# A change to a kernel

A Trainium2 kernel in raw Bass. Each change is traced through the code before it is run; then its result is given, and at the end why.

## The inputs

From the reference program:

~~~python
D_MODEL = 1024
BATCH = 1
SEQ = 256
DEPTH = 2
DEC_BATCH = 8
DEC_SEQ = 1
PAST_LEN = 2048
PAGE_SIZE = 128
N_META = 16
NH_M = 4
DH_M = 128
W_M = NH_M * DH_M
MLSTM_CHUNK = 128
C_CONV = 512
CONV_W = 31
H_A = 8
KV_A = 2
DH_A = 64
ROT_DIM = DH_A // 4
ROPE_THETA = 500000.0
WINDOW = 128
ATTN_BLOCK = WINDOW
D_FF = 2816
FFN_CONV_W = 3
IN_SIZES = (W_M, W_M, W_M, NH_M, NH_M, W_M, C_CONV, C_CONV, H_A * DH_A, KV_A * DH_A, KV_A * DH_A, 3 * D_MODEL)
IN_COLS = sum(IN_SIZES)
RMS_EPS = 1e-6
LN_EPS = 1e-5
kernel_name = "hybrid_mlstm_conformer_swa_step"
_drawn_inputs = setup_inputs
def setup_inputs(seed: int = 0) -> dict:
    key = jax.random.key(seed)
    ks = list(jax.random.split(key, 40))
    def nrm(shape, scale):
        return scale * jax.random.normal(ks.pop(), shape, jnp.float32)
    wb = min(WINDOW, PAST_LEN)
    d = {}
    d['x_prompt'] = nrm((BATCH, SEQ, D_MODEL), 1.0)
    d['x_sample'] = nrm((DEC_BATCH, DEC_SEQ, D_MODEL), 1.0)
    d['state_mlstm_c'] = nrm((DEPTH, DEC_BATCH, NH_M, DH_M, DH_M), 0.05)
    d['state_mlstm_n'] = nrm((DEPTH, DEC_BATCH, NH_M, DH_M), 0.1)
    d['state_mlstm_m'] = nrm((DEPTH, DEC_BATCH, NH_M), 1.0)
    d['state_conv'] = nrm((DEPTH, DEC_BATCH, CONV_W - 1, C_CONV), 0.5)
    d['cache_swa_k'] = nrm((DEPTH, DEC_BATCH, wb, KV_A, DH_A), 1.0)
    d['cache_swa_v'] = nrm((DEPTH, DEC_BATCH, wb, KV_A, DH_A), 1.0)
    d['state_ffn_conv'] = nrm((DEPTH, DEC_BATCH, FFN_CONV_W - 1, D_FF), 1.0)
    d['meta_tokens'] = nrm((N_META, D_MODEL), 1.0)
    d['norm1_g'] = 1.0 + nrm((DEPTH, D_MODEL), 0.02)
    d['w_in'] = nrm((DEPTH, D_MODEL, IN_COLS), D_MODEL ** -0.5)
    d['b_igate'] = nrm((DEPTH, NH_M), 0.1)
    d['b_fgate'] = 3.0 + nrm((DEPTH, NH_M), 0.5)
    d['w_mlstm_out'] = nrm((DEPTH, W_M, D_MODEL), W_M ** -0.5)
    d['w_dconv'] = nrm((DEPTH, CONV_W, C_CONV), CONV_W ** -0.5)
    d['b_dconv'] = nrm((DEPTH, C_CONV), 0.02)
    d['ln_conv_g'] = 1.0 + nrm((DEPTH, C_CONV), 0.02)
    d['ln_conv_b'] = nrm((DEPTH, C_CONV), 0.02)
    d['w_conv_out'] = nrm((DEPTH, C_CONV, D_MODEL), C_CONV ** -0.5)
    d['attn_sinks'] = nrm((DEPTH, H_A), 0.5)
    d['w_attn_out'] = nrm((DEPTH, H_A * DH_A, D_MODEL), (H_A * DH_A) ** -0.5)
    d['b_merge'] = nrm((DEPTH, 3 * D_MODEL), 0.02)
    d['w_out'] = nrm((DEPTH, D_MODEL, D_MODEL), D_MODEL ** -0.5)
    d['norm2_g'] = 1.0 + nrm((DEPTH, D_MODEL), 0.02)
    d['w_ffn_gate'] = nrm((DEPTH, D_MODEL, D_FF), D_MODEL ** -0.5)
    d['w_ffn_up'] = nrm((DEPTH, D_MODEL, D_FF), D_MODEL ** -0.5)
    d['w_ffn_conv'] = nrm((DEPTH, FFN_CONV_W, D_FF), FFN_CONV_W ** -0.5)
    d['b_ffn_conv'] = nrm((DEPTH, D_FF), 0.02)
    d['w_ffn_down'] = nrm((DEPTH, D_FF, D_MODEL), D_FF ** -0.5)
    d['final_norm_g'] = 1.0 + nrm((D_MODEL,), 0.02)
    return d
def setup_inputs(seed=0):
    import zlib
    import numpy as np
    out = dict(_drawn_inputs(seed))
    spreads = {}
    factors = {'attn_sinks': 5.553, 'b_merge': 3.838, 'final_norm_g': 2.797}
    for name, (base, spread) in spreads.items():
        noise = np.random.default_rng([zlib.crc32(name.encode()), seed]).standard_normal(out[name].shape)
        drawn = base * np.exp(spread * noise) if base else spread * noise
        out[name] = __import__('jax').numpy.asarray(drawn.astype(out[name].dtype))
    for name, factor in factors.items():
        out[name] = (out[name] * factor).astype(out[name].dtype)
    return out
~~~

## The kernel

This version passes the check below. Parts that the changes do not touch are left out, as marked.

~~~python
from contextlib import ExitStack
import numpy as np
import concourse.bass as bass
from concourse import mybir
F32 = mybir.dt.float32
F32R = mybir.dt.float32r
ALU = mybir.AluOpType
ACT = mybir.ActivationFunctionType
AX = mybir.AxisListType
P = 128
D_MODEL = 1024
SEQ = 256
DEPTH = 2
NS = 8
PAST_LEN = 2048
N_META = 16
NH_M = 4
# ... lines 18 to 33 left out
NP = N_META + SEQ
T = NP + NS
KD = D_MODEL // P
KC = C_CONV // P
KF = D_FF // P
BLOCKS = [(0, 128), (128, 128), (256, 16)]
# ... lines 40 to 45 left out
GLU_B = GLU_A + C_CONV
Q_A = GLU_B + C_CONV
# ... lines 48 to 54 stand in the diff
for _name, _w in CONST_WIDTHS:
    CONST_AT[_name] = (_at, _at + _w)
# ... lines 57 to 70 left out
def constants():
    c = np.zeros((P, CONST_COLS), np.float32)
    def part(name):
        a, b = CONST_AT[name]
        return c[:, a:b]
# ... lines 76 to 81 left out
    part("cos")[:] = 1.0
    for head in range(2):
        base = head * DH_A
        part("cos")[base:base + half] = np.cos(ang)
        part("cos")[base + half:base + ROT_DIM] = np.cos(ang)
        part("sin")[base:base + half] = -np.sin(ang)
        part("sin")[base + half:base + ROT_DIM] = np.sin(ang)
        for i in range(half):
            part("rot")[base + i, base + half + i] = 1.0
            part("rot")[base + half + i, base + i] = 1.0
    q = np.arange(P)[:, None]
    k = np.arange(P)[None, :]
    part("amask")[:, :P] = np.where(k >= q, 0.0, -MASKED)
# ... lines 95 to 101 stand in the diff
        g, jb = divmod(r, R_A * NS)
        part("half")[r, g * DH_A:(g + 1) * DH_A] = 1.0
        part("eye32")[r, jb] = 1.0
    for b in range(NS):
        part("eye32")[2 * R_A * NS + b, b] = 1.0
# ... lines 107 to 157 left out
RAW_THROUGH = []
for _n in range(N_PIECES):
# ... lines 160 to 165 stand in the diff
TAPS_AT = [BUSY.get(n, 4) if CONV_FROM <= n < CONV_TO else 0 for n in range(N_PIECES)]
assert sum(TAPS_AT) >= KC * CONV_W
# ... lines 168 to 192 left out
Y_BLOCKS = [(N_META, P), (N_META + P, P), (NP, NS)]
def program(nc, ins, outs):
# ... lines 195 to 198 left out
    with ExitStack() as ctx:
        def sb(name, shape, dt=F32):
            return ctx.enter_context(nc.sbuf_tensor(name, shape, dt))
        w_at = (nc.sbuf_base + 31) // 32 * 32
        w_raw = [sb(f"w_raw{i}", [P, 1024]) for i in range(SLOTS)]
        w_lo = [nc.alloc_sbuf_tensor_at(f"w_lo{i}", [P, 1024], F32R, offset=w_at + 4096 * i) for i in range(SLOTS)]
        w_hi = [sb(f"w_hi{i}", [P, 1024], F32R) for i in range(SLOTS)]
        x = sb("x", [P, KD, T])
# ... lines 207 to 218 stand in the diff
        sb("arena", [P, arena_floats])
        def at(name, shape, offset_floats, dt=F32):
            size = int(np.prod(shape[1:]))
            assert offset_floats + size <= arena_floats, (name, offset_floats, size)
            zone[name] = (offset_floats, offset_floats + size)
            return nc.alloc_sbuf_tensor_at(name, shape, dt, offset=arena_at + 4 * offset_floats)
        TK = KC * T
# ... lines 226 to 232 left out
        conv_lo = at("conv_lo", [P, KC, T], o + TK, F32R)
        sig_b = at("sig_b", [P, KC, T], o)
        conv_total = at("conv_total", [P, 2, T], o)
        conv_sq = at("conv_sq", [P, KC, T], o + TK)
        o += 2 * TK
        merged = at("merged", [P, KD, T], o)
        x_squares = at("x_squares", [P, KD, T], o)
        u_pad = at("u_pad", [P, KC, HIST + NP], o)
# ... lines 241 to 246 stand in the diff
        ffn_end = o
        act_hi = at("act_hi", [P, KF, T], 0, F32R)
# ... lines 249 to 252 left out
        qa_t = at("qa_t", [P, R_A, T], o); o += TK
# ... lines 254 to 256 left out
        att_hi = at("att_hi", [P, R_A, T], o, F32R); o += TK
        cache_v_rows = at("cache_v_rows", [P, NS, P], o); o += NS * P
        key_t = at("key_t", [P, NS, P], o)
        att_lo = at("att_lo", [P, R_A, T], o, F32R); o += TK
# ... lines 261 to 275 left out
        kv_rows = at("kv_rows", [P, 4 * P], zone["probs_t"][0])
        o = zone["va_rows"][0]
# ... lines 278 to 285 left out
        conv_raw = at("conv_raw", [120, NS, P], o); o += TK
        qm_t = at("qm_t", [P, NH_M, T], o); o += TK
        vm_t = at("vm_t", [P, NH_M, T], o)
        num_all = at("num_all", [P, NH_M, T], o); o += TK
        o_sig = at("o_sig", [P, NH_M, T], o); o += TK
# ... lines 291 to 297 stand in the diff
        a_row = at("a_row", [4, NP], o + T + NP)
        wt_row = at("wt_row", [4, NP], o + T + 2 * NP); o += TK
# ... lines 300 to 306 left out
        assert o <= zone["cache_k_rows"][0]
        n_rows = at("n_rows", [36, P], zone["km_rows"][0])
        conv_std = at("conv_std", [P, 2, T], zone["km_rows"][0] + P)
        o = zone["o_sig"][0]
# ... lines 311 to 331 left out
        work = [ctx.enter_context(nc.psum_tensor(f"work{i}", [P, 512], F32)) for i in range(5)]
        tile_banks = ps_tile + work[2:5]
        def con(name, rows=P):
            a, b = CONST_AT[name]
            return const[0:rows, a:b]
# ... lines 337 to 340 left out
        def sem(name, per_layer, before=0):
            s = ctx.enter_context(nc.semaphore(name))
            counts[name] = (per_layer, before)
            return s
        def value(name, l, k):
            per_layer, before = counts[name]
            return l * per_layer + before + k
# ... lines 348 to 354 left out
        conv_in = sem("conv_in", 16)
        keys_in = sem("keys_in", 16)
# ... lines 357 to 362 stand in the diff
        stored = sem("stored", 16 * STORES)
        y_stored = sem("y_stored", 0, 64)
# ... lines 365 to 382 left out
        dw_spread = sem("dw_spread", 1)
# ... lines 384 to 400 left out
        hist_ready = sem("hist_ready", 3)
        keys_ready = sem("keys_ready", 2)
# ... lines 403 to 408 stand in the diff
        unit_exp = sem("unit_exp", 30)
        pt_ready = sem("pt_ready", PT_THROUGH[-1])
# ... lines 411 to 418 left out
        masks_ready = sem("masks_ready", 0)
# ... lines 420 to 439 left out
        tap_done = sem("tap_done", KC * CONV_W)
        hist_sum = sem("hist_sum", 5)
# ... lines 442 to 447 stand in the diff
        s_out = sem("s_out", 2)
        s_lo = sem("s_lo", 1)
# ... lines 450 to 480 left out
        ident, ones = con("ident"), con("ones")
        def units_of(u):
            blk, pair = UNITS[u]
            q0, nq = BLOCKS[blk]
            k0 = max(0, q0 - WINDOW)
            nk = q0 + nq - k0
            return blk, pair, q0, nq, k0, nk
# ... lines 488 to 494 stand in the diff
            whole = slot[:, 0:nk * ncol].rearrange("p (k n) -> p k n", k=nk)
            if kind in W_COLS:
# ... lines 497 to 511 left out
            if kind == "down":
                rows = w_ffn_down[l, k0 * P:(k0 + nk) * P, i * ncol:(i + 1) * ncol]
# ... lines 514 to 517 left out
        def _(sp):
# ... lines 519 to 524 left out
            for l in range(DEPTH):
# ... lines 526 to 528 left out
                def load_vectors():
# ... lines 530 to 544 left out
                    sp.dma_start(ffn_raw[:, 0:2, :], hist[0:2 * P].rearrange("(i p) c -> p i c", p=P)).then_inc(ffn_in, 16)
                    sp.dma_start(ffn_raw[0:NS * 2 * KF - 2 * P, 2, :], hist[2 * P:NS * 2 * KF]).then_inc(ffn_in, 16)
                def load_states():
# ... lines 548 to 551 left out
                    with nc.allow_non_contiguous_dma(reason="a few words"):
# ... lines 553 to 555 left out
                        sp.dma_start(sink_b, attn_sinks[l].rearrange("(a h) -> a h", a=1).to_broadcast([P, H_A])).then_inc(tiny_in, 16)
                        sp.dma_start(sink_s, attn_sinks[l].rearrange("(h a c) -> h a c", a=1, c=1)
                                     .to_broadcast([H_A, NS, 1])).then_inc(tiny_in, 16)
# ... lines 559 to 580 left out
                def store_kv():
                    sp.wait_ge(kv_ready, value("kv_ready", l, 1))
                    sp.dma_start(p_k[l, 0].rearrange("t g d -> t (g d)"), kv_rows[:, 0:P]).then_inc(kv_stored, 16)
# ... lines 584 to 589 stand in the diff
                        sp.dma_start(p_m[l].rearrange("a h -> h a"), m_row[:, NP - 1:NP]).then_inc(stored, 16)
                        sp.dma_start(s_m[l].rearrange("b h -> h b"), m_row[:, NP:T]).then_inc(stored, 16)
# ... lines 592 to 605 left out
                def stores_done():
                    sp.wait_ge(conv_stored, value("conv_stored", l, 32))
                    sp.wait_ge(c_stored[0], value("c_stored0", l, 32))
                    sp.wait_ge(c_stored[1], value("c_stored1", l, 32))
# ... lines 610 to 615 stand in the diff
                         90: [shift_windows], 132: [store_ffn], N_PIECES - 2: [stores_done]}
                for n in range(N_PIECES):
# ... lines 618 to 624 left out
            for half in range(2):
                cols = slice(half * 512, (half + 1) * 512)
# ... lines 627 to 632 left out
        def _(pe):
            mm, turn = nc.tensor.matmul, nc.tensor.transpose
# ... lines 635 to 653 left out
            for l in range(DEPTH):
                def turn_norm():
                    pe.wait_ge(norm_in, value("norm_in", l, 16))
                    mm(work[1][:, 0:KD], vec_raw[0:KD, 0, :], ident[0:KD, 0:KD], start=True, stop=True).then_inc(vec_turned, 1)
# ... lines 658 to 751 left out
                def rotate():
# ... lines 753 to 755 left out
                    for i, bank in enumerate((0, 3, 4, 1, 2)):
# ... lines 757 to 759 left out
                        mm(work[bank][:, 0:T], con("rot"), src, start=True, stop=True).then_inc(rotated, 1)
                def move_f():
                    pe.wait_ge(took_dve, value("took_dve", l, DVE_NO["if", 0] + 1))
                    pe.wait_ge(rope_sin, value("rope_sin", l, 1))
                    mm(work[0][0:64, 0:T], con("sel_f", 8), if_rows[:, :], start=True, stop=True).then_inc(f_moved, 1)
                def turn_kv():
# ... lines 766 to 770 left out
                    turn(work[3][0:NS, 3 * P:4 * P], va_t[:, NP:T], ident).then_inc(kv_turned, 1)
# ... lines 772 to 785 left out
                def turn_sample_scores():
                    pe.wait_ge(s_keys_ready, value("s_keys_ready", l, 1))
                    mm(work[2][0:64, 0:P], s_keys[:, :], ident, start=True, stop=True).then_inc(s_turned, 1)
                def turn_sample_probs():
                    pe.wait_ge(s_self, value("s_self", l, 1))
                    mm(work[1][:, P:P + 64], s_rows[:, 0:P], ident[0:64, 0:64], start=True, stop=True)
                    mm(work[1][:, P + 64:P + 96], con("half", 64), p_self[:, :], start=True, stop=True).then_inc(s_turned, 1)
# ... lines 793 to 801 left out
                def score_unit(u):
                    blk, pair, q0, nq, k0, nk = units_of(u)
                    if u == 0:
                        pe.wait_ge(s_out, value("s_out", l, 2))
                        pe.wait_ge(row_step, value("row_step", l, 1))
# ... lines 807 to 812 left out
                def turn_probs(u):
                    blk, pair, q0, nq, k0, nk = units_of(u)
# ... lines 815 to 827 left out
                def values_unit(u):
                    blk, pair, q0, nq, k0, nk = units_of(u)
# ... lines 830 to 832 left out
                    elif pair == 0:
                        pe.wait_ge(att_lo_ready, value("att_lo_ready", l, blk))
# ... lines 835 to 842 left out
                def turn_ml(i):
                    t0, n = BLOCKS[i]
# ... lines 845 to 853 left out
                    for h in range(NH_M):
                        turn(work[bk][0:n, h * P:(h + 1) * P], km_t[:, h, t0:t0 + n], ident)
                    for h in range(NH_M):
                        m = turn(work[bv][0:n, h * P:(h + 1) * P], vm_t[:, h, t0:t0 + n], ident)
                    m.then_inc(ml_turned, 1)
                def turn_a_wt():
                    pe.wait_ge(dw_ready, value("dw_ready", l, 2))
                    pe.wait_ge(att_lo_ready, value("att_lo_ready", l, 3))
                    for i, (t0, n) in enumerate(BLOCKS):
# ... lines 863 to 872 stand in the diff
                    pe.wait_ge(ml_rows_ready, value("ml_rows_ready", l, 2))
                    pe.wait_ge(v_padded, value("v_padded", l, 1))
                    for h in range(NH_M):
                        turn(work[2][0:STACK, h * P:(h + 1) * P], dk_pad[:, h, :, :].rearrange("p r b -> p (r b)")[:, 0:STACK], ident)
                    for h in range(NH_M):
                        m = turn(work[3][0:STACK, h * P:(h + 1) * P], v_pad[:, h, :, :].rearrange("p r b -> p (r b)")[:, 0:STACK], ident)
                    m.then_inc(sk_turned, 1)
                def outer(i):
# ... lines 881 to 886 left out
                    mm(work[3][:, 0:512], dk_stack[:, h * P:(h + 1) * P],
                       vd[:, 4 * half:4 * half + 4, :].rearrange("p b v -> p (b v)"), start=True, stop=True).then_inc(outer_done, 1)
                def nums_sample(h):
# ... lines 890 to 892 left out
                    for b in range(NS):
                        m = mm(work[4][:, T + h * NS + b:T + h * NS + b + 1], c_head[h % 2][:, b, :], qm_t[:, h, NP + b:NP + b + 1],
                               start=True, stop=True)
                    m.then_inc(nums_done, 1)
                def score_ml(h):
                    if h == 0:
                        pe.wait_ge(km_rows_ready, value("km_rows_ready", l, 3))
# ... lines 900 to 911 stand in the diff
                def nums_prompt(h):
                    pe.wait_ge(ml_p_ready, value("ml_p_ready", l, 2 * h + 2))
# ... lines 914 to 920 left out
                    v = [vm_rows[0:ns, blk, h, 0:P] for blk, ns, _, _, _ in SOURCES]
                    v_one = [vm_rows[0:ns, blk, h, :] for blk, ns, _, _, _ in SOURCES]
                    k = [km_rows[0:ns, blk, h * P:(h + 1) * P] for blk, ns, _, _, _ in SOURCES]
                    for blk, ns, t0, nt, c in SOURCES:
                        mm(work[2][:, t0:NP], v[blk], decay_d[0:ns, c:c + nt], start=(blk == 0), stop=(blk == 2))
                    for blk, ns, t0, nt, c in SOURCES:
                        m = mm(work[2][:, NP:NP + P + 1], k[blk], v_one[blk], start=(blk == 0), stop=(blk == 2),
                               skip_group_check=True)
                    m.then_inc(num_done, 1)
                    rows = slice(32 * h, 32 * h + 32)
# ... lines 931 to 934 left out
                def sum_conv():
                    pe.wait_ge(ml_p_ready, value("ml_p_ready", l, 8))
                    pe.wait_ge(conv_added, value("conv_added", l, 3))
                    mm(work[0][:, 0:T], ones[:, 0:P], conv_total[:, 0, :], start=True, stop=True).then_inc(ln_summed, 1)
                def sum_conv_squares():
                    pe.wait_ge(conv_added, value("conv_added", l, 6))
                    pe.wait_ge(dots_inv, value("dots_inv", l, 1))
                    mm(work[1][:, 0:T], ones[:, 0:P], conv_total[:, 1, :], start=True, stop=True).then_inc(ln_summed, 1)
                def spread_m():
                    pe.wait_ge(ml_p_ready, value("ml_p_ready", l, 8))
                    pe.wait_ge(dw_ready, value("dw_ready", l, 3))
                    mm(work[1][:, 0:T], con("sel32", 4), if_rows[0:4, :], start=True, stop=True).then_inc(m_spread, 1)
                def turn_n():
                    pe.wait_ge(n_kept, value("n_kept", l, 4))
                    pe.wait_ge(c_new, value("c_new", l, 8))
                    mm(work[3][0:36, 0:P], n_all, ident, start=True, stop=True).then_inc(n_turned, 1)
# ... lines 951 to 1029 left out
            for j in range(6):
                half, i = divmod(j, 3)
                t0, n = Y_BLOCKS[i]
# ... lines 1033 to 1046 left out
        def _(act):
            go = nc.scalar.activation
            def root_mean(w_sum, n, eps, src, dst, signal):
                act.wait_ge(*w_sum)
                go(dst, src, ACT.Sqrt, bias=eps, scale=1.0 / n).then_inc(signal, 1)
# ... lines 1052 to 1055 left out
            go(mask_r[:, 0:P], ident, ACT.Copy).then_inc(masks_ready, 1)
# ... lines 1057 to 1060 left out
            for l in range(DEPTH):
                def split_hi(n):
                    act.wait_ge(raw_in[n % SLOTS], value(f"raw_in{n % SLOTS}", l, RAW_THROUGH[n]))
                    r, h, _ = split_views(n, 0, PIECES[n][2])
                    go(h, r, ACT.Copy).then_inc(w_hi_ready, 1)
                def first_norm():
                    root_mean((squares_summed, value("squares_summed", l, 0)), D_MODEL, RMS_EPS, work[0][:, 0:T], rms[:, :], rms_ready)
                    act.wait_ge(vec_turned, value("vec_turned", l, 1))
                    go(vec[:, 0:KD], work[1][:, 0:KD], ACT.Copy).then_inc(vec_ready, 1)
                    split_hi(2)
                    for c in range(KD):
                        act.wait_ge(h_ready, value("h_ready", l, c + 1))
                        go(h_hi[:, c, :], h_full[:, c, :], ACT.Copy).then_inc(h_hi_ready, 1)
                def second_norm_hi(c):
                    f = first_token(l, "out")
                    act.wait_ge(took_dve, value("took_dve", l, DVE_NO["out", c] + 1))
                    go(xg_hi[:, c, f:T], x[:, c, f:T], ACT.Copy, scale=vcol("norm2", c)).then_inc(h_hi_ready, 1)
                def take(tile):
                    kind, t = tile
                    f = first_token(l, kind)
                    if kind == "gate":
# ... lines 1082 to 1084 left out
                        go(last_gates[:, :, t], gate_raw[:, t % 2, T - 10:T], ACT.Copy).then_inc(last_gate_kept, 1)
                        go(gate_buf[:, t % 4, f:T], gate_raw[:, t % 2, f:T], ACT.Identity, bias=vcol("b_ffn", t),
                           scale=vcol("w_ffn", 2 * KF + t)).then_inc(gate_first, 1)
# ... lines 1088 to 1111 left out
                def take_vectors():
                    act.wait_ge(vec_turned, value("vec_turned", l, 2))
                    go(vec[:, KD:VEC_COLS], work[1][:, KD:VEC_COLS], ACT.Copy).then_inc(vec_ready, 1)
                    act.wait_ge(vec_turned, value("vec_turned", l, 3))
                    go(ffn_hist[:, :], work[2][:, 0:NS * 2 * KF], ACT.Copy).then_inc(vec_ready, 1)
                def take_history():
                    for half in range(2):
                        act.wait_ge(conv_turned, value("conv_turned", l, half + 1))
                        go(u_hist[:, 4 * half:4 * half + 4, :, :].rearrange("p b t c -> p (b t c)"), work[3 + half][:, 0:480],
                           ACT.Copy).then_inc(hist_ready, 1)
                def take_conv_rows():
                    act.wait_ge(conv_turned, value("conv_turned", l, 3))
                    go(conv_rows[:, :], work[0][0:HIST, :], ACT.Copy)
                    go(conv_rows_s[:, :], work[3][0:NS, :], ACT.Copy).then_inc(hist_ready, 1)
# ... lines 1126 to 1130 left out
                def take_kv():
                    act.wait_ge(kv_turned, value("kv_turned", l, 1))
                    go(kv_rows[:, 0:2 * P], work[3][:, 0:2 * P], ACT.Copy)
                    go(kv_rows[0:NS, 2 * P:4 * P], work[3][0:NS, 2 * P:4 * P], ACT.Copy).then_inc(kv_ready, 1)
                    act.wait_ge(kv_turned, value("kv_turned", l, 2))
                    go(va_rows[:, 0:2, :].rearrange("p i d -> p (i d)"), work[4][:, 0:2 * P], ACT.Copy)
                    go(va_rows[0:N_META, 2, :], work[4][0:N_META, 2 * P:3 * P], ACT.Copy).then_inc(kv_ready, 1)
                def log_forget():
# ... lines 1139 to 1141 left out
                    go(lf_row[:, :], lf_row[:, :], ACT.Exp, scale=-1.0).then_inc(log_step, 1)
# ... lines 1143 to 1145 left out
                def weights_ml():
                    act.wait_ge(row_step, value("row_step", l, 10))
# ... lines 1148 to 1153 stand in the diff
                    go(s_keys[:, 32:64], work[2][:, P:P + 32], ACT.Copy).then_inc(s_keys_ready, 1)
                def exp_sample():
# ... lines 1156 to 1159 left out
                def take_sample_probs():
                    act.wait_ge(s_turned, value("s_turned", l, 2))
                    go(p_keys[:, :], work[1][:, P:P + 64], ACT.Copy).then_inc(s_p_ready, 1)
                def sample_att_hi():
                    act.wait_ge(s_out, value("s_out", l, 2))
                    go(att_hi[:, :, NP:T], att_s[:, :, :], ACT.Copy).then_inc(att_hi_ready, 1)
                def exp_unit(u):
                    blk, pair, q0, nq, k0, nk = units_of(u)
# ... lines 1168 to 1175 left out
                def take_probs(u):
                    blk, pair, q0, nq, k0, nk = units_of(u)
# ... lines 1178 to 1182 left out
                    for i, (c, n) in enumerate(key_chunks(nk)):
                        go(probs_t[0:n, u % 2, i * 512:i * 512 + R_A * nq], work[2 + i][0:n, 0:R_A * nq], ACT.Copy).then_inc(pt_ready, 1)
                def block_att_hi(blk):
                    q0, nq = BLOCKS[blk]
                    act.wait_ge(pv_done, value("pv_done", l, 4 * blk + 4))
# ... lines 1188 to 1194 left out
                def take_sample_ml():
                    act.wait_ge(sk_turned, value("sk_turned", l, 1))
                    go(dk_stack[:, :], work[2][0:STACK, :], ACT.Copy).then_inc(sk_rows_ready, 1)
                    go(v_stack[:, :], work[3][0:STACK, :], ACT.Copy).then_inc(sk_rows_ready, 1)
# ... lines 1199 to 1206 left out
                def take_nums(h):
                    act.wait_ge(num_done, value("num_done", l, h + 1))
                    go(num_all[:, h, 0:NP], work[2][:, 0:NP], ACT.Copy).then_inc(num_ready, 1)
                    go(c_prompt[:, h, :], work[2][:, NP:NP + P], ACT.Copy).then_inc(c_prompt_ready, 1)
                    go(n_all[:, 32 + h:33 + h], work[2][:, NP + P:NP + P + 1], ACT.Copy).then_inc(n_kept, 1)
# ... lines 1212 to 1214 left out
                def silu_conv():
# ... lines 1216 to 1218 left out
                    for c in range(KC):
                        act.wait_ge(conv_silu, value("conv_silu", l, c + 1))
                        go(conv_hi[:, c, :], uc[:, c, :], ACT.Copy).then_inc(conv_hi_ready, 1)
                def sample_nums():
                    act.wait_ge(nums_done, value("nums_done", l, 4))
                    go(num_all[:, :, NP:T], work[4][:, T:T + 32].rearrange("p (h b) -> p h b", h=NH_M), ACT.Copy).then_inc(num_ready, 1)
# ... lines 1225 to 1228 left out
                def take_n():
                    act.wait_ge(n_turned, value("n_turned", l, 1))
                    go(n_rows[:, :], work[3][0:36, 0:P], ACT.Copy).then_inc(n_ready, 1)
                def ml_his():
                    for h in range(NH_M):
                        act.wait_ge(hm_ready, value("hm_ready", l, h + 1))
                        go(ml_hi[:, h, :], num_all[:, h, :], ACT.Copy).then_inc(ml_hi_ready, 1)
                def merged_his(n):
                    for kind, t in PIECES[n][4]:
                        act.wait_ge(merged_ready, value("merged_ready", l, KD + t + 1))
                        f = first_token(l, kind)
                        go(h_hi[:, t, f:T], merged[:, t, f:T], ACT.Copy).then_inc(merged_hi_ready, 1)
# ... lines 1241 to 1245 left out
                def act_his(n):
                    for kind, t in PIECES[n][4]:
                        f = first_token(l, kind)
                        act.wait_ge(took_dve, value("took_dve", l, DVE_NO["up", t] + 1))
                        go(act_hi[:, t, f:T], gate_buf[:, t % 4, f:T], ACT.Copy).then_inc(act_hi_ready, 1)
                def take_gate_rows():
                    act.wait_ge(gates_turned, value("gates_turned", l, 1))
                    go(gate_rows[:, :, :].rearrange("p i c -> p (i c)"), work[1][0:110, 0:2 * P], ACT.Copy).then_inc(gate_rows_ready, 1)
# ... lines 1254 to 1258 left out
                for n in range(N_PIECES):
# ... lines 1260 to 1279 left out
                        take_conv_rows()
                    if n == 10:
# ... lines 1282 to 1288 stand in the diff
                        take_kv()
                    if n == 18:
# ... lines 1291 to 1297 left out
                        exp_unit(SCORES_AT.index(n - 1))
                    if n in TURN_AT:
# ... lines 1300 to 1305 stand in the diff
                    if n == 42:
                        take_ml_rows(2)
# ... lines 1308 to 1353 left out
        def _(pool):
# ... lines 1355 to 1360 left out
            for l in range(DEPTH):
# ... lines 1362 to 1374 left out
                def rope_cosine():
                    pool.wait_ge(tables_in, 16)
                    for i in range(5):
                        q = qa_t[:, i, :] if i < R_A else ka_t[:, :]
                        pool.wait_ge(rotated, value("rotated", l, i + 1))
                        tt(q, q, con("cos"), ALU.mult).then_inc(rope_cos, 1)
                def scale_c(h):
# ... lines 1382 to 1384 left out
                    tt(c, c, dw_b[:, h, NS:2 * NS].unsqueeze(2).to_broadcast([P, NS, P]), ALU.mult).then_inc(c_scaled, 1)
                def spread_v(h):
# ... lines 1387 to 1390 left out
                    tt(vd[:, :, :], v_stack[:, h * P:(h + 1) * P].bitcast(F32).unsqueeze(1).to_broadcast([STACK, NS, P]),
                       con("eye32", STACK)[:, 0:NS].unsqueeze(2).to_broadcast([STACK, NS, P]), ALU.mult).then_inc(vd_ready, 1)
                def pad_samples():
# ... lines 1394 to 1397 left out
                    tt(v_pad[:, :, :, 0:NS], vm_t[:, :, NP:T].unsqueeze(2).to_broadcast([P, NH_M, 3, NS]),
                       ones[:, 0:96].rearrange("p (h r b) -> p h r b", h=NH_M, r=3), ALU.mult).then_inc(v_padded, 1)
# ... lines 1400 to 1424 left out
        def _(dve):
# ... lines 1426 to 1445 left out
            for l in range(DEPTH):
                def split_lo(n):
                    dve.wait_ge(w_hi_ready, value("w_hi_ready", l, n + 1))
                    r, h, lo = split_views(n, 0, PIECES[n][2])
                    tt(lo, r, h.bitcast(F32), ALU.subtract).then_inc(w_split[n % SLOTS], 1)
                def first_norm():
# ... lines 1452 to 1455 left out
                    def lo(c):
                        dve.wait_ge(h_hi_ready, value("h_hi_ready", l, c + 1))
                        tt(h_lo[:, c, :], h_full[:, c, :], h_hi[:, c, :].bitcast(F32), ALU.subtract).then_inc(h_lo_ready, 1)
# ... lines 1459 to 1463 left out
                def second_norm_lo(c):
# ... lines 1465 to 1469 left out
                    stt(xg_lo[:, c, f:T], x[:, c, f:T], vcol("norm2", c), xg_hi[:, c, f:T].bitcast(F32), ALU.mult, ALU.subtract).then_inc(h_lo_ready, 1)
# ... lines 1471 to 1544 left out
                def conv_sample():
# ... lines 1546 to 1548 left out
                    tt(flat, flat, vcol("w_dconv", 0, 120).unsqueeze(1).to_broadcast([P, NS, 120]), ALU.mult).then_inc(hist_sum, 1)
# ... lines 1550 to 1559 left out
                    tt(dst, dst, vcol("b_dconv", 0, 4).unsqueeze(2).to_broadcast([P, KC, NS]), ALU.add).then_inc(hist_sum, 1)
                def rope():
                    dve.wait_ge(tables_in, 16)
                    for i, bank in enumerate((0, 3, 4, 1, 2)):
# ... lines 1564 to 1568 left out
                        tt(tmp, work[bank][:, 0:T], con("sin"), ALU.mult).then_inc(rope_sin, 1)
# ... lines 1570 to 1576 left out
                def row_stage():
                    steps = [0]
                    def step(ins, wait=True):
                        steps[0] += 1
                        ins.then_inc(row_step, 1)
                        if wait:
                            dve.wait_ge(row_step, value("row_step", l, steps[0]))
# ... lines 1584 to 1595 left out
                    step(tt(d, ig[:, NP:T], m_row[:, NP:T], ALU.subtract), wait=False)
# ... lines 1597 to 1610 left out
                def softmax_sample_2():
# ... lines 1612 to 1619 left out
                    ts(p_self[:, :], con("eye32", 64), s_rows[:, P:P + 1], None, ALU.mult).then_inc(s_self, 1)
                def output_sample():
                    dve.wait_ge(s_pv_done, value("s_pv_done", l, 1))
                    tt(att_s[:, :, :], work[1][:, P + 64:P + 96].rearrange("p (j b) -> p j b", j=R_A),
                       va_t[:, NP:T].unsqueeze(1).to_broadcast([P, R_A, NS]), ALU.mult).then_inc(s_out, 1)
# ... lines 1625 to 1627 left out
                def sample_att_lo():
                    dve.wait_ge(att_hi_ready, value("att_hi_ready", l, 1))
                    tt(att_lo[:, :, NP:T], att_s[:, :, :], att_hi[:, :, NP:T].bitcast(F32), ALU.subtract).then_inc(s_lo, 1)
                def softmax_unit_1(u):
                    blk, pair, q0, nq, k0, nk = units_of(u)
# ... lines 1633 to 1640 left out
                    for g in range(KV_A):
                        stt(scores[0:nq, u % 2, 2 * g * nk:2 * (g + 1) * nk].rearrange("p (j k) -> p j k", j=2),
                            work[g][0:nq, 0:2 * nk].rearrange("p (j k) -> p j k", j=2), DH_A ** -0.5,
                            mask.unsqueeze(1).to_broadcast([nq, 2, nk]), ALU.mult, ALU.add).then_inc(masked, 1)
# ... lines 1645 to 1653 left out
                    tt(rest, sink, top, ALU.subtract).then_inc(unit_max, 1)
                def softmax_unit_2(u):
                    blk, pair, q0, nq, k0, nk = units_of(u)
# ... lines 1657 to 1663 left out
                    tt(s, s, sm[0:nq, 8:12].unsqueeze(2).to_broadcast([nq, R_A, nk]), ALU.mult).then_inc(unit_p, 1)
                def block_att_lo(blk):
                    q0, nq = BLOCKS[blk]
# ... lines 1667 to 1672 stand in the diff
                    dve.tensor_copy(small[0:N_META, 72:80], work[4][0:N_META, 16:24]).then_inc(a_wt_ready, 1)
                def km_weighted(i):
# ... lines 1675 to 1677 left out
                    tt(km_rows[0:n, i, :].rearrange("p (h d) -> p h d", h=NH_M),
                       work[(0, 2, 0)[i]][0:n, :].rearrange("p (h d) -> p h d", h=NH_M),
                       a_wt[0:n, i, 4:8].unsqueeze(2).to_broadcast([n, NH_M, P]), ALU.mult).then_inc(km_rows_ready, 1)
                def sample_dk():
# ... lines 1682 to 1684 left out
                    tt(dk_pad[:, :, :, 0:NS], km_t[:, :, NP:T].unsqueeze(2).to_broadcast([P, NH_M, 3, NS]),
                       dw_b[:, :, 0:NS].unsqueeze(2).to_broadcast([P, NH_M, 3, NS]), ALU.mult).then_inc(dk_ready, 1)
# ... lines 1687 to 1693 left out
                def sample_lows():
                    for k, (stack, bank, rows) in enumerate(((dk_stack, 2, slice(64, 72)), (v_stack, 3, slice(32, 40)))):
                        dve.wait_ge(sk_rows_ready, value("sk_rows_ready", l, k + 1))
                        tt(stack[rows, :], work[bank][rows, :], stack[rows, :].bitcast(F32), ALU.subtract).then_inc(sk_lo_ready, 1)
# ... lines 1698 to 1719 left out
                def conv_los():
                    for c in range(KC):
                        dve.wait_ge(conv_hi_ready, value("conv_hi_ready", l, c + 1))
                        tt(conv_lo[:, c, :], uc[:, c, :], conv_hi[:, c, :].bitcast(F32), ALU.subtract).then_inc(conv_lo_ready, 1)
# ... lines 1724 to 1729 left out
                def divide_nums():
# ... lines 1731 to 1735 left out
                    for h in range(NH_M):
                        dve.wait_ge(ml_hi_ready, value("ml_hi_ready", l, h + 1))
                        tt(ml_lo[:, h, :], num_all[:, h, :], ml_hi[:, h, :].bitcast(F32), ALU.subtract).then_inc(ml_lo_ready, 1)
                def merged_los(n):
                    for kind, t in PIECES[n][4]:
                        dve.wait_ge(merged_hi_ready, value("merged_hi_ready", l, t + 1))
                        f = first_token(l, kind)
                        tt(h_lo[:, t, f:T], merged[:, t, f:T], h_hi[:, t, f:T].bitcast(F32), ALU.subtract).then_inc(merged_lo_ready, 1)
                def act_los(n):
                    for kind, t in PIECES[n][4]:
                        f = first_token(l, kind)
                        dve.wait_ge(act_hi_ready, value("act_hi_ready", l, t + 1))
                        tt(act_lo[:, t, f:T], gate_buf[:, t % 4, f:T], act_hi[:, t, f:T].bitcast(F32), ALU.subtract).then_inc(act_lo_ready, 1)
# ... lines 1749 to 1753 left out
                for n in range(N_PIECES):
# ... lines 1755 to 1781 left out
                    if n - 1 in VALUES_AT[1::2]:
# ... lines 1783 to 1788 stand in the diff
                        km_weighted(0)
# ... lines 1790 to 1840 left out
~~~

## The check

Each version is built for the chip and then run in the instruction-level simulator with its race detector on. The run must end, and the outputs must be finite and agree with the reference within bounds. A version can fail by a data race, a semaphore race, a deadlock, NaN or inf, wrong values, a read of memory that it has not written, or a refusal by the build. The simulator fills memory that was never written with NaN and refuses most reads of bytes that still belong to an earlier tile.

## Change 1, to the kernel above

~~~diff
--- before.py
+++ after.py
@@ -48,7 +48,7 @@
 K_A = Q_A + H_A * DH_A
 G_PRE = K_A + 2 * KV_A * DH_A
 CONST_WIDTHS = [("ident", P), ("ones", NP), ("rot", P), ("cos", T), ("sin", T), ("amask", 2 * P),
-                ("pmask", P), ("sel", NH_M * P), ("sel32", P), ("sel_f", 64),
+                ("pmask", P), ("sel32", P), ("sel_f", 64),
                 ("half", P), ("eye32", R_A * NS)]
 CONST_AT = {}
 _at = 0
@@ -95,7 +95,6 @@
     part("amask")[:, P:] = np.where(k <= q, 0.0, -MASKED)
     part("pmask")[:] = np.where(q <= k, 0.0, MASKED)
     for h in range(NH_M):
-        part("sel")[h, h * P:(h + 1) * P] = 1.0
         part("sel32")[h, 32 * h:32 * h + 32] = 1.0
         part("sel_f")[NH_M + h, h] = 1.0
     for r in range(2 * R_A * NS):
@@ -160,6 +159,8 @@
     RAW_THROUGH.append((RAW_THROUGH[_n - SLOTS] if _n >= SLOTS else 0) + 16 * DMAS[_n])
 SQ_STEPS = 2 * KD - 2
 GROUPS = [STEP["glub", 0], STEP["out", 0], STEP["gate", 0]]
+SOURCES = [(0, 128, 0, 272, 0), (1, 128, 128, 144, 272), (2, 16, 256, 16, 416)]
+SOURCE_COLS = 432
 UNITS = [(blk, pair) for blk in range(3) for pair in range(2)]
 CONV_FROM, CONV_TO = 8, 51
 BUSY = {10: 2, 14: 0, 15: 0, 16: 3, 17: 1, 18: 1, 19: 0, 20: 1, 39: 0, 40: 3, 41: 1, **{n: 2 for n in range(21, 37, 2)}}
@@ -207,12 +208,16 @@
         h_hi = sb("h_hi", [P, KD, T], F32R)
         h_lo = sb("h_lo", [P, KD, T], F32R)
         const = sb("const", [P, CONST_COLS])
+        raw_at = (nc.sbuf_base + 31) // 32 * 32
         vec_raw = sb("vec_raw", [P, 3, P])
+        ffn_raw = sb("ffn_raw", [P, 3, P])
+        cm_rows = nc.alloc_sbuf_tensor_at("cm_rows", [P, SOURCE_COLS], F32, offset=raw_at)
+        cm_rows_r = nc.alloc_sbuf_tensor_at("cm_rows_r", [P, SOURCE_COLS], F32R, offset=raw_at)
         vec = sb("vec", [P, VEC_COLS])
-        ffn_raw = sb("ffn_raw", [P, 3, P])
         ffn_hist = sb("ffn_hist", [P, NS * 2 * KF])
         small = sb("small", [P, 128])
-        mask_r = sb("mask_r", [P, 2 * P], F32R)
+        mask_r = sb("mask_r", [P, P + SOURCE_COLS], F32R)
+        ones_r = sb("ones_r", [P, P], F32R)
         zone = {}
         arena_at = (nc.sbuf_base + 31) // 32 * 32
         arena_floats = 30016
@@ -241,6 +246,8 @@
         u_new = at("u_new", [P, KC, NS], o + KC * (HIST + NP))
         u_hist = at("u_hist", [P, NS, HIST, KC], o + KC * (HIST + NP + NS))
         assert KC * (HIST + NP + NS) + 960 <= KD * T
+        cm_parts = at("cm_parts", [4, 3, NP], zone["u_hist"][0])
+        cm_parts_r = at("cm_parts_r", [4, 3, NP], zone["u_hist"][0], F32R)
         o += KD * T
         uc = at("uc", [P, KC, T], o)
         o += TK
@@ -291,7 +298,8 @@
         ml_hi = at("ml_hi", [P, NH_M, T], o, F32R)
         if_rows = at("if_rows", [8, T], o)
         m_row = at("m_row", [4, T], o + T)
-        cdw_row = at("cdw_row", [4, NP + 2 * NS], o + 2 * T); o += TK
+        cdw_row = at("cdw_row", [4, NP + 2 * NS], o + 2 * T)
+        dw_diag = at("dw_diag", [4, NH_M, 2 * NS], o + 2 * T + NP + 2 * NS); o += TK
         ml_lo = at("ml_lo", [P, NH_M, T], o, F32R)
         lf_row = at("lf_row", [4, T], o)
         b_row = at("b_row", [4, NP], o + T)
@@ -357,6 +365,7 @@
         values_in = sem("values_in", 16)
         tiny_in = sem("tiny_in", 16 * 5)
         c_in = [sem(f"c_in{i}", 32) for i in range(2)]
+        cm_in = sem("cm_in", 48)
         shifted = sem("shifted", 64)
         conv_stored = sem("conv_stored", 32)
         kv_stored = sem("kv_stored", 64)
@@ -403,6 +412,7 @@
         kv_ready = sem("kv_ready", 2)
         log_step = sem("log_step", 3)
         dw_ready = sem("dw_ready", 3)
+        cm_hi_ready = sem("cm_hi_ready", 1)
         s_keys_ready = sem("s_keys_ready", 1)
         s_exp = sem("s_exp", 2)
         s_p_ready = sem("s_p_ready", 1)
@@ -442,6 +452,8 @@
         rope_sin = sem("rope_sin", 5)
         roped = sem("roped", 5)
         row_step = sem("row_step", 10)
+        cm_rest = sem("cm_rest", 3)
+        dw_diag_ready = sem("dw_diag_ready", 1)
         qk_ready = sem("qk_ready", 1)
         s_max = sem("s_max", 9)
         s_self = sem("s_self", 1)
@@ -488,7 +500,6 @@
         GROUP_ROWS = [slice(g * DH_A, (g + 1) * DH_A) for g in range(KV_A)]
         def key_chunks(nk):
             return [(0, P)] + ([(P, nk - P)] if nk > P else [])
-        SOURCES = [(0, 128, 0, 272, 0), (1, 128, 128, 144, 272), (2, 16, 256, 16, 416)]
         def weight_source(l, n):
             kind, i, nk, ncol, _, k0 = PIECES[n]
             slot = w_raw[n % SLOTS]
@@ -584,6 +595,12 @@
                     sp.dma_start(p_v[l, 0].rearrange("t g d -> t (g d)"), kv_rows[:, P:2 * P]).then_inc(kv_stored, 16)
                     sp.dma_start(s_k[l, :, WINDOW - 1].rearrange("b g d -> b (g d)"), kv_rows[0:NS, 2 * P:3 * P]).then_inc(kv_stored, 16)
                     sp.dma_start(s_v[l, :, WINDOW - 1].rearrange("b g d -> b (g d)"), kv_rows[0:NS, 3 * P:4 * P]).then_inc(kv_stored, 16)
+                def lay_out_cm():
+                    sp.wait_ge(cm_rest, value("cm_rest", l, 3))
+                    rows = cm_rows[:, :].rearrange("(h q) t -> h q t", q=32)
+                    with nc.allow_non_contiguous_dma(reason="a few rows"):
+                        for blk, ns, t0, nt, c in SOURCES:
+                            sp.dma_start(rows[:, 0:3, c:c + nt], cm_parts[:, :, t0:NP]).then_inc(cm_in, 16)
                 def store_m():
                     sp.wait_ge(row_step, value("row_step", l, 8))
                     with nc.allow_non_contiguous_dma(reason="a few words"):
@@ -610,6 +627,7 @@
                     sp.wait_ge(kv_stored, value("kv_stored", l, 64))
                     sp.wait_ge(stored, value("stored", l, 16 * STORES))
                 other = {0: [load_norm], 3: [load_vectors], 6: [load_states], 14: [store_conv], 24: [store_kv], 28: [store_m],
+                         45: [lay_out_cm],
                          43: [lambda: load_c(0), lambda: load_c(1)],
                          50: [lambda: store_c(0)], 52: [lambda: load_c(2), lambda: store_c(1)], 54: [lambda: load_c(3)],
                          57: [lambda: store_c(2)], 59: [lambda: store_c(3)], 60: [store_c_prompt], 64: [store_n],
@@ -863,10 +881,9 @@
                         for c, row in ((8 * i, a_row), (8 * i + 4, wt_row)):
                             mm(work[4][0:n, c:c + 4], row[:, t0:t0 + n], ident[0:4, 0:4], start=True, stop=True)
                 def spread_dw():
-                    for h in range(NH_M):
-                        m = mm(work[4][:, 32 + 16 * h:48 + 16 * h], con("sel", 4)[:, h * P:(h + 1) * P], cdw_row[:, NP:NP + 2 * NS],
-                               start=True, stop=True)
-                    m.then_inc(dw_spread, 1)
+                    pe.wait_ge(dw_diag_ready, value("dw_diag_ready", l, 1))
+                    mm(work[4][:, 32:96], ones[0:4, 0:P], dw_diag[:, :, :].rearrange("p h c -> p (h c)"), start=True, stop=True)\
+                        .then_inc(dw_spread, 1)
                 def turn_sample_ml():
                     pe.wait_ge(dk_ready, value("dk_ready", l, 2))
                     pe.wait_ge(km_rows_ready, value("km_rows_ready", l, 2))
@@ -900,12 +917,11 @@
                         pe.wait_ge(ml_rows_ready, value("ml_rows_ready", l, 3))
                     else:
                         pe.wait_ge(ml_p_ready, value("ml_p_ready", l, 2 * h))
-                    pe.wait_ge(masks_ready, 2)
-                    for blk, ns, t0, nt, c in SOURCES:
-                        w = min(nt, P)
-                        mm(work[0][0:ns, c:c + nt], con("sel", 4)[:, h * P:h * P + ns], cdw_row[:, t0:t0 + nt], start=True, stop=False,
-                           skip_group_check=True)
-                        mm(work[0][0:ns, c:c + w], mask_r[:, 0:ns], mask_r[:, P:P + w], start=False, stop=True, skip_group_check=True)
+                    pe.wait_ge(masks_ready, 7)
+                    pe.wait_ge(cm_in, value("cm_in", l, 48))
+                    three = slice(32 * h, 32 * h + 3)
+                    mm(work[0][:, 0:SOURCE_COLS], ones_r[three, :], cm_rows_r[three, :], start=True, stop=False)
+                    mm(work[0][:, 0:SOURCE_COLS], mask_r[:, 0:P], mask_r[:, P:P + SOURCE_COLS], start=False, stop=True)
                     for blk, ns, t0, nt, c in SOURCES:
                         m = mm(work[1][0:ns, c:c + nt], km_t[:, h, blk * P:blk * P + ns], qm_t[:, h, t0:t0 + nt], start=True, stop=True)
                     m.then_inc(ml_scored, 1)
@@ -1148,6 +1164,9 @@
                     go(cdw_row[:, NP:NP + 2 * NS], cdw_row[:, NP:NP + 2 * NS], ACT.Exp).then_inc(dw_ready, 1)
                     go(wt_row[:, :], a_row[:, :], ACT.Exp, bias=cm_last).then_inc(dw_ready, 1)
                     go(if_rows[0:4, :], m_row[:, :], ACT.Exp, scale=-1.0).then_inc(dw_ready, 1)
+                def split_cm():
+                    act.wait_ge(row_step, value("row_step", l, 10))
+                    go(cm_parts_r[:, 0, :], cdw_row[:, 0:NP], ACT.Copy).then_inc(cm_hi_ready, 1)
                 def take_sample_scores():
                     act.wait_ge(s_scored, value("s_scored", l, 1))
                     go(s_keys[:, 0:32], work[1][:, P:P + 32], ACT.Copy)
@@ -1282,7 +1301,12 @@
                         take_keys()
                         if l == 0:
                             act.wait_ge(tables_in, 16)
-                            go(mask_r[:, P:2 * P], con("pmask"), ACT.Copy).then_inc(masks_ready, 1)
+                            go(ones_r[:, :], ones[:, 0:P], ACT.Copy).then_inc(masks_ready, 1)
+                            for blk, ns, t0, nt, c in SOURCES:
+                                w = min(nt, P)
+                                go(mask_r[:, P + c:P + c + w], con("pmask")[:, 0:w], ACT.Copy).then_inc(masks_ready, 1)
+                                if nt > w:
+                                    go(mask_r[:, P + c + w:P + c + nt], ones[:, 0:nt - w], ACT.Copy, scale=0.0).then_inc(masks_ready, 1)
                     if n == 16:
                         log_forget()
                         take_sample_scores()
@@ -1300,6 +1324,8 @@
                         take_probs(TURN_AT.index(n))
                     if n - 1 in VALUES_AT[1::2]:
                         block_att_hi(VALUES_AT.index(n - 1) // 2)
+                    if n == 36:
+                        split_cm()
                     if n == 40:
                         take_ml_rows(0)
                         take_ml_rows(1)
@@ -1667,6 +1693,17 @@
                     dve.wait_ge(att_hi_ready, value("att_hi_ready", l, blk + 2))
                     tt(att_lo[:, :, q0:q0 + nq], work[4][:, 0:R_A * nq].rearrange("p (j q) -> p j q", j=R_A),
                        att_hi[:, :, q0:q0 + nq].bitcast(F32), ALU.subtract).then_inc(att_lo_ready, 1)
+                def split_cm():
+                    dve.wait_ge(cm_hi_ready, value("cm_hi_ready", l, 1))
+                    tt(cm_parts[:, 2, :], cdw_row[:, 0:NP], cm_parts_r[:, 0, :].bitcast(F32), ALU.subtract).then_inc(cm_rest, 1)
+                    dve.wait_ge(cm_rest, value("cm_rest", l, 1))
+                    dve.tensor_copy(cm_parts_r[:, 1, :], cm_parts[:, 2, :]).then_inc(cm_rest, 1)
+                    dve.wait_ge(cm_rest, value("cm_rest", l, 2))
+                    tt(cm_parts_r[:, 2, :], cm_parts[:, 2, :], cm_parts_r[:, 1, :].bitcast(F32), ALU.subtract).then_inc(cm_rest, 1)
+                def lay_out_dw():
+                    dve.wait_ge(dw_ready, value("dw_ready", l, 1))
+                    tt(dw_diag[:, :, :], cdw_row[:, NP:NP + 2 * NS].unsqueeze(1).to_broadcast([4, NH_M, 2 * NS]),
+                       ident[0:4, 0:4].unsqueeze(2).to_broadcast([4, NH_M, 2 * NS]), ALU.mult).then_inc(dw_diag_ready, 1)
                 def take_a_wt():
                     dve.wait_ge(dw_spread, value("dw_spread", l, 1))
                     dve.tensor_copy(small[:, 56:72], work[4][:, 0:16]).then_inc(a_wt_ready, 1)
@@ -1783,6 +1820,9 @@
                         block_att_lo(VALUES_AT.index(n - 1) // 2)
                     if n in SCORES_AT:
                         softmax_unit_1(SCORES_AT.index(n))
+                    if n == 38:
+                        lay_out_dw()
+                        split_cm()
                     if n == 39:
                         take_a_wt()
                         sample_dk()
~~~

### Trace

1. Hunks in order.
- CONST_WIDTHS and `constants()`: `sel` (512 columns) goes.
- `SOURCES` moves up; `SOURCE_COLS = 432`.
- SBUF: `ffn_raw` now follows `vec_raw`; `cm_rows` and `cm_rows_r` [128, 432] overlay both from `raw_at`; `mask_r` becomes [128, 560]; new `ones_r` [128, 128].
- Arena: `cm_parts` and `cm_parts_r` [4, 3, 272] over `u_hist`; `dw_diag` [4, 4, 16] behind `cdw_row`.
- Semaphores: `cm_in` 48, `cm_hi_ready` 1, `cm_rest` 3, `dw_diag_ready` 1.
- SP: `lay_out_cm`, three DMAs at n = 45.
- PE: `spread_dw` becomes one matmul into work[4] columns 32:96; `score_ml` becomes two matmuls into work[0] columns 0:432.
- ACT: `split_cm` at n = 36, and mask building.
- DVE: `lay_out_dw` and `split_cm` at n = 38.

2. Space. Per partition, const loses 512 floats, `mask_r` gains 304 and `ones_r` adds 128: net minus 80 floats. `vec_raw` plus `ffn_raw` hold 768 floats, so 432 columns fit. `cm_parts` needs 3*272 = 816 floats against the 960 of `u_hist`. `dw_diag` ends at 560 + 272 + 16 + 64 = 912 floats, inside TK = 1120. Other aliases of that tail stand in omitted lines.

3. Mask counts. The ident copy gives 1 and `ones_r` 2. Source 0 (w = 128, nt = 272) adds two, source 1 (128, 144) adds two, source 2 (16, 16) adds one: 7, as `pe.wait_ge(masks_ready, 7)` asks. Columns written are 0:128, 128:272, 272:400, 400:416 and 416:432. No gap remains, and `ones` has 272 columns for the 144 read. In the rows that each source uses, the identity times this mask gives the same triangle as before and zero elsewhere.

4. PSUM group in `score_ml`. The first matmul starts over [128, 432], 1728 bytes of one bank. The second, `start=False`, covers exactly the same rows and columns, so every element accumulates onto a set bit. Rows 16 to 127 of the last block are extra but unused. The 3-row operands start at 0, 32, 64, 96, legal row tiles. Could the two row tiles collide in the bank? The second matmul uses all row groups, including the first's, and the Trainium skill's TensorE page (TensorE: Matmul & The Clock Gate) has matmuls start and end in program order.

5. `spread_dw`. `dw_diag[k, h, c] = cdw[k, c] * ident[k, h]`; ones over four rows sum it to `cdw[h, c]` at column 16h + c, matching the old selection. DVE waits on `dw_ready` 1 (the Exp), and PE on `dw_diag_ready`. `lay_out_dw` precedes `take_a_wt` (n = 39) on DVE, so that pair forms no cycle. PE's earlier wait for `att_lo_ready` 3 needs block 2's low part; its exact piece number is in omitted lines.

6. The three-part split. ACT writes part 0 after `row_step` 10. DVE waits for `cm_hi_ready`, writes the rest to part 2 (`cm_rest` 1), waits, rounds it to part 1 (2), waits, and subtracts in place (3). Each same-engine read has its wait. Layer 1 values are 4, 5, 6. The sum of the three parts restores `cdw_row` closely. All DVE operands start at partition 0.

7. Overwriting `vec_raw` and `ffn_raw`. `take_vectors` on ACT waits for `vec_turned` 3 before ACT reaches n = 36. Then `cm_hi_ready`, `cm_rest` and the SP wait follow, so the old reads are over. In layer 1 the reload follows `stores_done`, behind layer 0's stores, whose c_prompt data comes after the scores. This order closes through the store waits, although the lines of `load_norm` are omitted.

8. `cm_parts` over `u_hist`. `conv_sample` is the earlier reader, on DVE; its placement is omitted. Merged data shares the zone and so does `u_pad`, which taps use until n = 51. PE waits for `cm_in` before the scores, so the DMA's reads are bounded on that side.

9. DMA counts. Three DMAs of 16 make 48; PE waits for 48, then 96. Widths are 272, 144 and 16, equal to `NP - t0`. Only the full count is waited for, so sharing one semaphore is sound.

10. DMA destination. `rows = cm_rows[:, :].rearrange("(h q) t -> h q t", q=32)` and `rows[:, 0:3, c:c + nt]` give dims [32 rows, 4], [1 row, 3], [1, nt]. Which partition does q = 1 reach? The intent is partition 32h + 1. The Trainium skill's DMA page (DMA: Bandwidth & Descriptors) warns that an SBUF-side pattern whose non-leading dim steps whole partitions builds and runs but mis-addresses: the partition comes from dim 0 only, and later steps run inside that partition's row. The stated exemption is a destination walked through a DGE shape register, and this call shows none.

11. Following it through for h = 1, source 0. q = 0 lands at partition 32, columns 0:272. q = 1 lands at partition 32, floats 432:704 from `raw_at`, inside `ffn_raw`. q = 2 lands at floats 864:1136, past the 768 of both raws, into `vec` or `ffn_hist`. Partitions 33 and 34 are never given the middle and low parts.

12. The reader is `mm(work[0][:, 0:SOURCE_COLS], ones_r[three, :], cm_rows_r[three, :], ...)` with `three` = 32:35. It adds leftover layer vectors or FFN history from rows 33 and 34 to the decay exponent, an error of ordinary size rather than a rounding residue. Vectors used later are damaged too.

13. Does anything repair this? The source `cm_parts[:, :, t0:NP]` steps within partitions and is sound, but it does not change the destination. No other line writes rows 32h + 1 and 32h + 2. If the simulator indexed the pattern flatly, the layout would be exactly as intended and everything above would pass. That uncertainty is real.

14. Weighing. Counts, PSUM grouping, arithmetic and the visible order close. The one access against a stated rule is the destination of `lay_out_cm`. As that page says it builds and runs, the expected failure is finite wrong values in the mLSTM outputs. A refusal of the pattern is next likeliest, and a pass under flat indexing remains quite possible.

Verdict before the run: it gives wrong values (chance of passing: 45 in 100).

### Result

The version was refused by the build.

~~~text
AssertionError: Cannot rearrange SBTensorHandle or PSumTensorHandle across different partitions
  line 1878, in kernel: program(nc, ins, outs)
  line 528, in program: @block.sync
  line 637, in _: move()
  line 600, in lay_out_cm: rows = cm_rows[:, :].rearrange("(h q) t -> h q t", q=32)
~~~

## Trying a fix

Step 10 found it: `rearrange("(h q) t -> h q t", q=32)` puts partition steps behind dim 0 of `cm_rows`, which the assertion refuses. A repair must name partition 32h + q in dim 0 and keep the counts exact; one DMA per row does so: 3 * 4 * 3 = 36, or 576.

~~~diff
--- before.py
+++ after.py
@@ -366,5 +366,5 @@
         tiny_in = sem("tiny_in", 16 * 5)
         c_in = [sem(f"c_in{i}", 32) for i in range(2)]
-        cm_in = sem("cm_in", 48)
+        cm_in = sem("cm_in", 576)
         shifted = sem("shifted", 64)
         conv_stored = sem("conv_stored", 32)
@@ -598,8 +598,9 @@
                 def lay_out_cm():
                     sp.wait_ge(cm_rest, value("cm_rest", l, 3))
-                    rows = cm_rows[:, :].rearrange("(h q) t -> h q t", q=32)
-                    with nc.allow_non_contiguous_dma(reason="a few rows"):
-                        for blk, ns, t0, nt, c in SOURCES:
-                            sp.dma_start(rows[:, 0:3, c:c + nt], cm_parts[:, :, t0:NP]).then_inc(cm_in, 16)
+                    for blk, ns, t0, nt, c in SOURCES:
+                        for h in range(NH_M):
+                            for q in range(3):
+                                sp.dma_start(cm_rows[32 * h + q:32 * h + q + 1, c:c + nt],
+                                             cm_parts[h:h + 1, q, t0:NP]).then_inc(cm_in, 16)
                 def store_m():
                     sp.wait_ge(row_step, value("row_step", l, 8))
@@ -919,5 +920,5 @@
                         pe.wait_ge(ml_p_ready, value("ml_p_ready", l, 2 * h))
                     pe.wait_ge(masks_ready, 7)
-                    pe.wait_ge(cm_in, value("cm_in", l, 48))
+                    pe.wait_ge(cm_in, value("cm_in", l, 576))
                     three = slice(32 * h, 32 * h + 3)
                     mm(work[0][:, 0:SOURCE_COLS], ones_r[three, :], cm_rows_r[three, :], start=True, stop=False)
~~~

Each DMA now has one partition and `nt` floats on both sides, so nothing steps across partitions behind dim 0. PE waits for 576 and then 1152, every increment counted. The risk lies in what the refusal hid: the float32r view over rows written by DMA, and the order of the overlays `cm_parts` and `cm_rows` against earlier users in left-out lines. The visible waits make a pass the likelier outcome. Chance of passing: 72 in 100.

The patched version read memory that it had not written, or went out of bounds.

~~~text
RuntimeError: Attempt to read data for sbuf tensor cm_parts_72 (id: 53) accessed memory that's potentially conflicting with
  - cm_parts_r_73 (line 229, 
~~~

### A second try, on top of the first

The pattern refusal is gone and a fault it hid shows. The message, cut after the name of one conflicting tensor, says that a read of `cm_parts` met bytes of `cm_parts_r`. ACT writes part 0 through `cm_parts_r`, DVE writes parts 1 and 2 through it, and `lay_out_cm` then reads all three through `cm_parts`, a second allocation at the same offset. The change set this off by giving one buffer two names. DVE also mixes the names. `cm_rows`, written by DMA, and `cm_rows_r`, read by `score_ml`, repeat the slip. A repair must make each read name the tensor that wrote those bytes; writing and reading each buffer under one tensor does so. `bitcast(F32)`, already used on `h_hi` and `att_hi`, gives the float32 view without a new owner, and keeps the DMA free of a cast.

~~~diff
--- before.py
+++ after.py
@@ -212,5 +212,4 @@
         vec_raw = sb("vec_raw", [P, 3, P])
         ffn_raw = sb("ffn_raw", [P, 3, P])
-        cm_rows = nc.alloc_sbuf_tensor_at("cm_rows", [P, SOURCE_COLS], F32, offset=raw_at)
         cm_rows_r = nc.alloc_sbuf_tensor_at("cm_rows_r", [P, SOURCE_COLS], F32R, offset=raw_at)
         vec = sb("vec", [P, VEC_COLS])
@@ -247,5 +246,4 @@
         u_hist = at("u_hist", [P, NS, HIST, KC], o + KC * (HIST + NP + NS))
         assert KC * (HIST + NP + NS) + 960 <= KD * T
-        cm_parts = at("cm_parts", [4, 3, NP], zone["u_hist"][0])
         cm_parts_r = at("cm_parts_r", [4, 3, NP], zone["u_hist"][0], F32R)
         o += KD * T
@@ -601,6 +599,6 @@
                         for h in range(NH_M):
                             for q in range(3):
-                                sp.dma_start(cm_rows[32 * h + q:32 * h + q + 1, c:c + nt],
-                                             cm_parts[h:h + 1, q, t0:NP]).then_inc(cm_in, 16)
+                                sp.dma_start(cm_rows_r[32 * h + q:32 * h + q + 1, c:c + nt].bitcast(F32),
+                                             cm_parts_r[h:h + 1, q, t0:NP].bitcast(F32)).then_inc(cm_in, 16)
                 def store_m():
                     sp.wait_ge(row_step, value("row_step", l, 8))
@@ -1697,9 +1695,9 @@
                 def split_cm():
                     dve.wait_ge(cm_hi_ready, value("cm_hi_ready", l, 1))
-                    tt(cm_parts[:, 2, :], cdw_row[:, 0:NP], cm_parts_r[:, 0, :].bitcast(F32), ALU.subtract).then_inc(cm_rest, 1)
+                    tt(cm_parts_r[:, 2, :].bitcast(F32), cdw_row[:, 0:NP], cm_parts_r[:, 0, :].bitcast(F32), ALU.subtract).then_inc(cm_rest, 1)
                     dve.wait_ge(cm_rest, value("cm_rest", l, 1))
-                    dve.tensor_copy(cm_parts_r[:, 1, :], cm_parts[:, 2, :]).then_inc(cm_rest, 1)
+                    dve.tensor_copy(cm_parts_r[:, 1, :], cm_parts_r[:, 2, :].bitcast(F32)).then_inc(cm_rest, 1)
                     dve.wait_ge(cm_rest, value("cm_rest", l, 2))
-                    tt(cm_parts_r[:, 2, :], cm_parts[:, 2, :], cm_parts_r[:, 1, :].bitcast(F32), ALU.subtract).then_inc(cm_rest, 1)
+                    tt(cm_parts_r[:, 2, :], cm_parts_r[:, 2, :].bitcast(F32), cm_parts_r[:, 1, :].bitcast(F32), ALU.subtract).then_inc(cm_rest, 1)
                 def lay_out_dw():
                     dve.wait_ge(dw_ready, value("dw_ready", l, 1))
~~~

Every write and read of the two buffers now goes through `cm_parts_r` or `cm_rows_r`, so neither can meet its own alias. Addresses, counts and waits stay as they were. What may still fail is a bitcast destination of a DMA feeding a float32r matmul, or an ordering fault in left-out lines of the overlaid `u_hist`, `vec_raw` and `ffn_raw`. No printed line uses a bitcast as a destination, which keeps the chance moderate. Chance of passing: 66 in 100.

The patched version passed the check.

The run confirms the patched version in the simulator; it was not run on a chip. It removes both faults for the check: each row is addressed through dim 0, and each buffer has one tensor. The first try changes the copies themselves. The second changes only the tensor through which the same bytes are named: engines, addresses, values and waits stay as they were, so it satisfies the simulator's check of ownership and mends no fault shown to matter on a chip. It gives up the three larger copies for 36 small ones. The second message names no reading line, so DVE's reads through `cm_parts`, mended together with `lay_out_cm`, were never shown to fail alone, nor was the `cm_rows_r` half.

## Why change 1 failed

Two rules decide the case. The builder's message gives the first: a `rearrange` on an SBUF tensor may not cross partitions. The Trainium skill's DMA page rests on a related ground, that the partition comes from dim 0 only, but describes such a pattern as one that builds; this form was refused earlier.

The check gives the second: the simulator refuses most reads through a tensor whose bytes belong to another one at the same address. Before the change neither `cm_rows` nor `cm_parts` existed, and the decay exponent came straight from `cdw_row` through `sel`.

On a chip. The build refuses this version, so no program exists and nothing reaches a chip.

The trace in hindsight. Step 10 found the deciding line, but took the page's "builds and runs" as the builder's behaviour. Steps 11 and 12 then computed addresses for a program that never existed, and step 14 ranked refusal second. The printed code gave a hint: the on-chip rearranges shown keep `p` whole, as in `slot[:, 0:nk * ncol].rearrange("p (k n) -> p k n", k=nk)`, while the leading dim is split on DRAM sources such as `hist[0:2 * P].rearrange("(i p) c -> p i c", p=P)`. That contrast suggests the rule; the message states it.

Step 6 followed the values and waits of the three parts but not which tensor each write and read names. Steps 1 and 13 saw the overlay and the DMA source without that question; step 13 called the source sound. Existing reads such as `h_hi[:, c, :].bitcast(F32)` show the form that keeps one owner.

Step 8 counts `u_pad` with the zone of `cm_parts`, but `u_pad` ends KC * NS floats before `u_hist`, so the two share no bytes and the taps do not matter there. The sums of steps 2, 3 and 9 recount correctly.

To carry over. When a change views an SBUF tensor through `rearrange`, check that the pattern leaves dim 0 whole; splitting the partition dim was refused at build here, whereas slices of dim 0 passed. When it gives one buffer two dtypes, check that each read names the tensor that wrote those bytes, with `bitcast` for the other dtype.
